# A change to a kernel

A Trainium2 kernel in raw Bass. Each change is traced through the code before it is run; then its result is given, and at the end why.

## The inputs

From the reference program:

~~~python
D_MODEL = 1024
BATCH = 1
SEQ = 256
DEPTH = 1
HEAD_DIM = 64
MIX_WIDTH = D_MODEL
ATT_HEADS = 8
GDN_HEADS = 8
ATT_WIDTH = ATT_HEADS * HEAD_DIM
GDN_WIDTH = GDN_HEADS * HEAD_DIM
MOBA_BLOCK = 256
MOBA_TOPK = 3
MOBA_QCHUNK = 32
GDN_CHUNK = 64
CONV_WIDTH = 4
D_FF = 4 * D_MODEL
REL_BUCKETS = 32
REL_MAX_EXACT = 16
REL_MAX_DIST = 128
EPS = 1e-6
IN_SIZES = [ATT_WIDTH, ATT_WIDTH, ATT_WIDTH, 3 * GDN_WIDTH, GDN_WIDTH, GDN_HEADS, GDN_HEADS]
IN_COLS = sum(IN_SIZES)
DEPTH_2 = 2
N_MIXERS = 2
HG_HEADS = 8
HG_DK = D_MODEL // HG_HEADS
HG_DV = D_MODEL // HG_HEADS
HG_KDIM = HG_HEADS * HG_DK
HG_VDIM = HG_HEADS * HG_DV
HG_CHUNK = 64
N_HGRN = (DEPTH_2 + 1) // 2
LRU_WIDTH = D_MODEL
LRU_BLOCKS = 4
LRU_BW = LRU_WIDTH // LRU_BLOCKS
LRU_C = 8.0
N_LRU = DEPTH_2 // 2
D_FF_2 = ((8 * D_MODEL // 3 + 255) // 256) * 256
_drawn_inputs = setup_inputs
def setup_inputs(seed=0):
    out = dict(first_inputs(seed))
    for name, value in second_inputs(seed + 1).items():
        if name != "x":
            out[name + "_2"] = value
    return out
def setup_inputs(seed=0):
    import zlib
    import numpy as np
    out = dict(_drawn_inputs(seed))
    spreads = {}
    factors = {'norm_mix_2': 3.694,
     'norm_ffn_2': 4.649,
     'norm_final_2': 8.067,
     'hgrn_lb_2': 8.0,
     'hgrn_norm_2': 7.008,
     'lru_conv_b_2': 14.595,
     'lru_ba_2': 64.0,
     'lru_bx_2': 62.279}
    for name, (base, spread) in spreads.items():
        noise = np.random.default_rng([zlib.crc32(name.encode()), seed]).standard_normal(out[name].shape)
        drawn = base * np.exp(spread * noise) if base else spread * noise
        out[name] = __import__('jax').numpy.asarray(drawn.astype(out[name].dtype))
    for name, factor in factors.items():
        out[name] = (out[name] * factor).astype(out[name].dtype)
    return out
~~~

## The kernel

This version passes the check below. Parts that the changes do not touch are left out, as marked.

~~~python
from contextlib import ExitStack
import numpy as np
import concourse.bass as bass
from concourse import mybir
F32 = mybir.dt.float32
F32R = mybir.dt.float32r
I32 = mybir.dt.int32
ALU = mybir.AluOpType
ACT = mybir.ActivationFunctionType
AX = mybir.AxisListType.X
P = 128
S = 256
D = 1024
KT = D // P
HD = 64
CH = 64
EPS = 1e-6
COLS = 256
NSLOT = 3
D_FF = 4096
D_FF2 = 2816
AQ, AK, AV, GQ, GK, GV, GZ, GA, GB = 0, 512, 1024, 1536, 2048, 2560, 3072, 3584, 3592
C_AQ, C_AK, C_AV, C_GQ, C_GK, C_GV, C_AB, C_Z = 0, 2, 4, 6, 8, 10, 12, 13
C_OUT = 15
C_FF = 19
FF_STEPS = D_FF // COLS
C_HF = C_FF + 2 * FF_STEPS
C_HQ, C_HV, C_HG = C_HF + 4, C_HF + 8, C_HF + 12
C_HOUT = C_HF + 16
C_FA = C_HOUT + 4
FF2_STEPS = D_FF2 // COLS
C_LU = C_FA + 3 * FF2_STEPS
C_LA, C_LX = C_LU + 4, C_LU + 5
C_LY = C_LX + 1
C_LOUT = C_LY + 4
C_FB = C_LOUT + 4
N_CHUNKS = C_FB + 3 * FF2_STEPS
VEC = {}
# ... lines 39 to 44 left out
N_VEC = _at
BIAS_W = 384
# ... lines 47 to 73 left out
def build(nc, io):
    ctx = ExitStack()
    def sb(name, shape, dt=F32):
        return ctx.enter_context(nc.sbuf_tensor(name, shape, dt))
    def sem(name):
        return ctx.enter_context(nc.semaphore(name))
    with ctx:
# ... lines 81 to 105 left out
        MIXERS = 17920
        ARENA = MIXERS + BIAS_W + 5 * S
        arena = sb("arena", [P, ARENA])
        bank = [ctx.enter_context(nc.psum_tensor(f"bank{i}", [P, 512], F32)) for i in range(8)]
        STAT = bank[3]
        bias_dram = nc.dram_tensor("bias_dram", (8, P, BIAS_W), F32, kind="Internal").ap()
        def ar(off, *dims):
            n = int(np.prod(dims))
            assert off + n <= ARENA
            v = arena[:, off:off + n]
            if len(dims) == 1:
                return v
            names = "abc"[:len(dims)]
            return v.rearrange(f"p ({' '.join(names)}) -> p {' '.join(names)}",
                               **{c: d for c, d in zip(names[1:], dims[1:])})
        bias_row = arena[0:8, MIXERS:MIXERS + BIAS_W]
        rows = arena[0:40, MIXERS + BIAS_W:ARENA].rearrange("p (a b) -> p a b", a=5)
        def vec(name, k):
            c = VEC[name] + k
            return vecs[:, c:c + 1]
        IDENT, CAUSAL, BLOCK = masks[:, 13, :], masks[:, 14, :], masks[:, 15, :]
# ... lines 127 to 129 left out
        s_whi = sem("s_whi")
# ... lines 131 to 146 left out
        def sg(name):
            if name not in named:
                named[name] = sem("m_" + name)
            return named[name]
        def up_view(w, c0):
            return w.rearrange("(k p) n -> p k n", p=P)[:, :, c0:c0 + COLS]
        def down_view(w, r0):
            return w[r0:r0 + COLS, :].rearrange("(k p) n -> p k n", p=P)
        def slot(t, n, shape):
            v = t[:, n % NSLOT, :]
            return v.rearrange("p (k n) -> p k n", k=8) if shape == "up" else \
                v.rearrange("p (k n) -> p k n", k=2)
# ... lines 159 to 175 left out
        def wait_slot_free(sp, n):
            if not isinstance(n, int) or n >= NSLOT:
                sp.wait_ge(s_wlo, n - NSLOT + 1)
        def load(sp, n, j, kind, w, c0):
            wait_slot_free(sp, n)
            if kind == "up":
                sp.dma_start(slot(raw, j, "up"), w.rearrange("(k p) n -> p k n", p=P)[:, :, bass.ds(c0, COLS)]
                             ).then_inc(s_landed[j % NSLOT], 16)
            else:
                sp.dma_start(slot(raw, j, "down"), w[bass.ds(c0, COLS), :].rearrange("(k p) n -> p k n", p=P)
                             ).then_inc(s_landed[j % NSLOT], 16)
        def landed_count(n):
            return 16 * (n // NSLOT + 1)
        def hi_part(act, n, i=None, on_pool=False):
            if on_pool:
                act.wait_ge(s_whi, n)
            d = 0 if i is None else i * 6
            act.wait_ge(s_landed[n % NSLOT], landed_count(n) + (0 if i is None else i * 32))
            if n == C_AB:
                act.wait_ge(s_ab, 16)
            if n >= NSLOT:
                act.wait_ge(s_used, n - NSLOT + 1 + d)
            if on_pool:
                nc.gpsimd.tensor_copy(w_hi[:, n % NSLOT, :], raw[:, n % NSLOT, :]).then_inc(s_whi, 1)
            else:
                nc.scalar.activation(w_hi[:, n % NSLOT, :], raw[:, n % NSLOT, :], ACT.Copy).then_inc(s_whi, 1)
        def lo_part(dve, n, i=None):
            dve.wait_ge(s_whi, n + 1 + (0 if i is None else i * 6))
            nc.vector.tensor_tensor(w_lo[:, n % NSLOT, :], raw[:, n % NSLOT, :],
                                    w_hi[:, n % NSLOT, :].bitcast(F32), ALU.subtract).then_inc(s_wlo, 1)
        AHEAD = 2
        def exists(n, i):
            return n + (6 * i if isinstance(i, int) else 0) < N_CHUNKS
        def swiglu_rounds(c):
            return (FF2_STEPS - 1) // 2 - (c == C_FB)
        def hi_ahead(act, n, i=None):
            if exists(n + AHEAD, i):
                hi_part(act, n + AHEAD, i)
        def lo_ahead(dve, n, i=None):
            if exists(n + AHEAD, i):
                lo_part(dve, n + AHEAD, i)
        def pair_mm(out, wh, wl, xh, xl, start, stop):
            nc.tensor.matmul(out, wh, xh, start=start, stop=False, skip_group_check=True)
            nc.tensor.matmul(out, wh, xl, start=False, stop=False, skip_group_check=True)
            return nc.tensor.matmul(out, wl, xh, start=False, stop=stop, skip_group_check=True)
# ... lines 221 to 233 left out
        def gemm_tok(pe, n, u, b, prod=None):
            pe.wait_ge(s_wlo, n + 1)
            if u >= 2:
                pe.wait_ge(s_free, u - 1)
            wh, wl = slot(w_hi, n, "up"), slot(w_lo, n, "up")
            for t in range(2):
                o = b[:, t * COLS:(t + 1) * COLS]
                for k in range(8):
                    xh, xl = x_hi[:, k, t * P:(t + 1) * P], x_lo[:, k, t * P:(t + 1) * P]
                    last = pair_mm(o, xh, xl, wh[:, k, :], wl[:, k, :], k == 0, k == 7)
            last.then_inc(s_used, 1)
        def gemm_down(pe, n, hslot, hcount, i=None, dh=0):
            pe.wait_ge(s_wlo, n + 1 + (0 if i is None else i * 6))
            pe.wait_ge(s_hlo, hcount + (0 if i is None else i * dh))
            wh, wl = slot(w_hi, n, "down"), slot(w_lo, n, "down")
            for k in range(2):
                for t in range(KT):
                    last = pair_mm(bank[4 + t // 2][:, (t % 2) * S:(t % 2 + 1) * S],
                                   wh[:, k, t * P:(t + 1) * P], wl[:, k, t * P:(t + 1) * P],
                                   h_hi[:, hslot, k * S:(k + 1) * S], h_lo[:, hslot, k * S:(k + 1) * S],
                                   False, True)
            last.then_inc(s_used, 1)
            return last
        def bank_of(u):
            return bank[u % 2]
        def ff_bank(j):
            return (j - 1) % 3
        def x_parts_hi(act, e, src, used, w=None, ks=range(8), version=None):
            act.wait_ge(s_used, used)
            for k in ks:
                if version is not None and k % 2 == 0:
                    act.wait_ge(s_x, 4 * (version - 1) + k // 2 + 1)
                if w is None:
                    nc.scalar.activation(x_hi[:, k, :], src[:, k, :], ACT.Copy).then_inc(s_xhi, 1)
                else:
                    nc.scalar.activation(x_hi[:, k, :], src[:, k, :], ACT.Copy,
                                         scale=vec(w[0], w[1] + k)).then_inc(s_xhi, 1)
        def x_parts_lo(dve, e, src, w=None, ks=range(8)):
            for k in ks:
                dve.wait_ge(s_xhi, 8 * e + k + 1)
                if w is None:
                    nc.vector.tensor_tensor(x_lo[:, k, :], src[:, k, :], x_hi[:, k, :].bitcast(F32),
                                            ALU.subtract).then_inc(s_xlo, 1)
                else:
                    nc.vector.scalar_tensor_tensor(x_lo[:, k, :], src[:, k, :], vec(w[0], w[1] + k),
                                                   x_hi[:, k, :].bitcast(F32), ALU.mult, ALU.subtract
                                                   ).then_inc(s_xlo, 1)
        SQ = ar(0, KT, S)
        def stat_square(act, r, src, sem_=None, before=0):
            if r:
                act.wait_ge(s_stat, r)
            for j in range(4):
                if sem_ is not None:
                    act.wait_ge(sem_, before + j + 1)
                nc.scalar.activation(SQ[:, 2 * j:2 * j + 2, :], src(j), ACT.Square).then_inc(s_sq, 1)
        def x_pair(j):
            return xT[:, 2 * j:2 * j + 2, :]
        def stat_sum(pe, r):
            if r:
                pe.wait_ge(s_sd, r)
            for k in range(KT):
                if k % 2 == 0:
                    pe.wait_ge(s_sq, 4 * r + k // 2 + 1)
                last = nc.tensor.matmul(STAT[:, 0:S], mean_mat[:, :], SQ[:, k, :], start=(k == 0), stop=(k == KT - 1))
            last.then_inc(s_stat, 1)
        def stat_sqrt(act, r):
            act.wait_ge(s_stat, r + 1)
            if r:
                act.wait_ge(s_rs, r)
            nc.scalar.activation(sd[:, :], STAT[:, 0:S], ACT.Sqrt, bias=eps_t[:, 0:1]).then_inc(s_sd, 1)
        def stat_recip(dve, r):
            dve.wait_ge(s_sd, r + 1)
            nc.vector.reciprocal(rstd[:, :], sd[:, :]).then_inc(s_rs, 1)
            dve.drain()
        rb2 = rstd[:, :].unsqueeze(1).to_broadcast([P, 2, S])
        def b2(b):
            return b[:, :].rearrange("p (a b) -> p a b", a=2)
        def barrier(eng, k):
            eng.drain().then_inc(s_bar, 1)
            eng.wait_ge(s_bar, 4 * (k + 1))
# ... lines 314 to 320 left out
        GP = ar(13312, 12, S + 3)
        HM, HN = ar(0, 8, P), ar(1024, 8, P)
# ... lines 323 to 334 left out
        R_A, R_G, R_T, R_B, R_L = range(5)
        def heads_of(g):
            return (4 * (g // 2) + g % 2, 4 * (g // 2) + g % 2 + 2)
        HX, HB, HQ, HK = ar(0, KT, S), ar(2048, KT, S), ar(4096, KT, S), ar(6144, KT, S)
        HV = ar(8192, 2, D)
        QK = [ar(10240, KT, S), ar(12288, KT, S)]
        HAT = ar(14336, 8, 2, P)
        OFF = ar(16384, 8, P)
        HXs = [HX, ar(17408, KT, S)]
        HG = shared[:, :].rearrange("p (a b) -> p a b", a=KT)
        LU = ar(0, KT, S + 3)
        UC, LY, LR, LI, LA, LE, LB = (ar(2304 + 2048 * j, KT, S) for j in range(7))
        HS = ar(0, KT, S)
        FT = ar(4096, 3, 2 * S)
        FH = ar(5632, 3, 2 * S)
        FU = ar(7168, 3, 2 * S)
        FS = ar(8704, 3, 2 * S)
        yT = ar(2048, KT, S)
        ytok = ar(4096, 2, D)
        H_GATES = FF_STEPS + FF2_STEPS
        U_W1 = 0
        U_OUT = 15
        U_FF = 19
        U_HG = U_FF + FF_STEPS
        U_HOUT = U_HG + 16
        U_FA = U_HOUT + 4
        U_LU = U_FA + 2 * FF2_STEPS
        U_LA = U_LU + 4
        U_LY = U_LA + 8
        U_LOUT = U_LY + 4
        U_FB = U_LOUT + 4
        def done(u):
            for first, c, n in ((U_W1, 0, C_FF + 1), (U_HG, C_HF, 22), (U_LU, C_LU, 4), (U_LY, C_LY, 4), (U_LOUT, C_LOUT, 6)):
                if first <= u < first + n:
                    return c + u - first + 1
            raise ValueError(u)
        def conv_weights(tap, g):
            c = VEC["conv_w"] + 12 * tap + 4 * g
            return vecs[:, c:c + 4].unsqueeze(2).to_broadcast([P, 4, S])
# ... lines 374 to 427 left out
        def _(pool):
# ... lines 429 to 449 left out
            pool.wait_ge(sg("as"), 4)
            for g, dst in enumerate((qT, kT)):
                pool.wait_ge(sg("gp"), g + 1)
                x, tap_term = GP[:, 4 * g:4 * g + 4, :], ar(1024, 4, S)
# ... lines 454 to 494 left out
                    if l == 7:
                        pool.drain()
                        nc.gpsimd.tensor_tensor(x[:, :, 0, :], x[:, :, 0, :],
                                                b[:, :, 1, CH - 1:CH].to_broadcast([P, KT, CH]), ALU.add)
                pool.drain().then_inc(sg("hXp"), 1)
            even_exponents(0)
            for l in range(8):
                if l < 7:
                    even_exponents(l + 1)
                pool.wait_ge(sg("hE"), l + 1)
                if l >= 2:
                    pool.wait_ge(sg("hS"), 4 * (l - 1))
                q, x = QK[l % 2], HXs[l % 2]
                if l < 7:
                    m = 1 << l
                    v = lambda t: t.rearrange("p k (b e m) -> p (k b) e m", e=2, m=m)
                    nc.gpsimd.tensor_tensor(v(q)[:, :, 0, :], v(HK)[:, :, 0, :], v(x)[:, :, 0, :], ALU.mult)
                else:
                    nc.gpsimd.tensor_tensor(q[:, :, 0:P], HK[:, :, 0:P], x[:, :, 0:P], ALU.mult)
                pool.drain().then_inc(sg("hQK"), 1)
            barrier(pool, 4)
            for n in range(C_LY, C_LY + 4):
                hi_part(pool, n + AHEAD, on_pool=True)
            barrier(pool, 5)
        @block.scalar
        def _(act):
            def copy(o, i):
                return nc.scalar.activation(o, i, ACT.Copy)
            act.wait_ge(s_const, 1)
            act.wait_ge(s_vec, 16)
            for n in range(AHEAD):
                hi_part(act, n)
            x_parts_hi(act, 0, xT, 0, ("pre_mix", 0), version=1)
            stat_square(act, 0, x_pair)
            hi_ahead(act, 0)
            stat_sqrt(act, 0)
            act.wait_ge(s_bias[1], 1)
            copy(bias_row[:, :], bank[4][0:8, 0:BIAS_W]).then_inc(s_bias[2], 1)
            def probabilities(hs):
                for h in hs:
                    for qt, (a, b) in enumerate(((0, 256), (256, 384))):
                        j = 2 * h + qt
                        nc.scalar.activation(Lg[:, h, a:b], Lg[:, h, a:b], ACT.Exp, bias=nmx[:, j:j + 1],
                                             accum_out=sums[:, j:j + 1])
            for n in range(1, C_Z):
                hi_ahead(act, n)
                if n == C_GK + 1:
                    act.wait_ge(sg("am"), 1)
                    probabilities(range(4))
                if n == C_GV:
                    probabilities(range(4, 8))
                    act.drain().then_inc(sg("ae"), 1)
            for g, dst in enumerate((qT, kT)):
                act.wait_ge(sg("conv"), g + 1)
                nc.scalar.activation(dst, dst, ACT.Silu).then_inc(sg("silu"), 1)
            act.drain()
            for g, dst in enumerate((qT, kT)):
                nc.scalar.activation(ar(1024 * g, 4, S), dst, ACT.Square).then_inc(sg("gsq"), 1)
            act.wait_ge(sg("ab"), 1)
# ... lines 554 to 602 left out
            barrier(act, 1)
            for n in (C_Z, C_Z + 1):
                hi_ahead(act, n)
            act.wait_ge(sg("z"), 1)
            nc.scalar.activation(zs, zs, ACT.Silu).then_inc(sg("zs"), 1)
# ... lines 608 to 623 left out
            for n in range(C_OUT, C_FF):
                hi_ahead(act, n)
            def norm_then_input(r_post, r, e, version, used, w, first):
                if r_post is not None:
                    stat_square(act, r_post, lambda j: mT[:, 2 * j:2 * j + 2, :], s_mT, 0 if r_post == 1 else 4)
                    stat_sqrt(act, r_post)
                x_parts_hi(act, e, xT, used, w, version=version)
                stat_square(act, r, x_pair)
                hi_ahead(act, first)
                stat_sqrt(act, r)
            def mlp_hi(hslot, count, i=None, d=0):
                act.wait_ge(s_h, count + (0 if i is None else i * d))
                nc.scalar.activation(h_hi[:, hslot, :], FH[:, hslot, :], ACT.Copy).then_inc(s_hhi, 1)
            norm_then_input(1, 2, 2, 2, C_FF, ("pre_mlp", 0), C_FF)
            mlp_hi(0, 1)
            with act.Fori(0, (FF_STEPS - 1) // 3) as i:
                for j in range(3):
                    n = C_FF + 1 + 2 * j
                    hi_ahead(act, n, i)
                    hi_ahead(act, n + 1, i)
                    mlp_hi((j + 1) % 3, j + 2, i, 3)
            hi_ahead(act, C_HF - 1)
            norm_then_input(3, 4, 3, 3, C_HF, ("norm_mix", 0), C_HF)
            barrier(act, 2)
            act.wait_ge(sg("lb"), 1)
            nc.scalar.activation(lbv[:, 2:4, :], lbv[:, 2:4, :], ACT.Exp).then_inc(sg("lbe"), 1)
            for n in range(C_HF + 1, C_HG):
                hi_ahead(act, n)
                if n == C_HF + 4:
                    act.wait_ge(sg("fl"), 1)
# ... lines 654 to 663 left out
            for l in range(8):
# ... lines 665 to 667 left out
                if l == 0:
                    for n in range(C_HG, C_HOUT):
                        hi_ahead(act, n)
                    act.wait_ge(sg("hg"), 1)
                    nc.scalar.activation(HG, HG, ACT.Silu).then_inc(sg("hgs"), 1)
# ... lines 673 to 690 left out
            for n in range(C_HOUT, C_FA):
                hi_ahead(act, n)
            def swiglu_act(c, e, r, version, w, step0, used):
                norm_then_input(None, r, e, version, used, w, c)
                hi_ahead(act, c + 1)
                def step(k, hslot, i=None):
                    d = 0 if i is None else i * 2
                    act.wait_ge(s_g2, k + 1 + d)
                    nc.scalar.activation(FS[:, hslot, :], FT[:, hslot, :], ACT.Silu).then_inc(s_silu, 1)
                    mlp_hi(hslot, k + FF_STEPS + 1, i, 2)
                step(step0, 0)
                def two_steps(i):
                    for j in range(2):
                        n = c + 2 + 3 * j
                        for t in range(3):
                            hi_ahead(act, n + t, i)
                        step(step0 + j + 1, (j + 1) % 2, i)
                with act.Fori(0, swiglu_rounds(c)) as i:
                    two_steps(i)
                if c == C_FB:
                    two_steps(swiglu_rounds(c))
                hi_ahead(act, c + 3 * FF2_STEPS - 1)
            swiglu_act(C_FA, 5, 5, 4, ("norm_ffn", 0), 0, C_FA)
            norm_then_input(None, 6, 6, 5, C_LU, ("norm_mix", 8), C_LU)
# ... lines 715 to 719 left out
            def gate_input_hi(j):
                act.wait_ge(sg("uc"), j + 1)
                if j == 3:
                    act.wait_ge(s_gate, 2)
                nc.scalar.activation(h_hi[:, j % 3, :].rearrange("p (a b) -> p a b", a=2),
                                     UC[:, 2 * j:2 * j + 2, :], ACT.Copy).then_inc(s_hhi, 1)
            def gate_sigmoids(b):
                for gate, (dst, vb) in enumerate(((LR, "ba"), (LI, "bx"))):
                    if b < 3:
                        act.wait_ge(s_gate, 2 * b + gate + 1)
                    else:
                        act.wait_ge(s_used, C_LA + gate + 1)
                    for t in range(2):
                        last = nc.scalar.activation(dst[:, 2 * b + t, :], b2(bank[(U_LA + gate) % 2])[:, t, :],
                                                    ACT.Sigmoid, bias=vec(vb, 2 * b + t))
                    last.then_inc(s_free, 1)
            for j in range(3):
                hi_ahead(act, C_LU + 1 + j)
                gate_input_hi(j)
            hi_ahead(act, C_LA)
            gate_sigmoids(0)
            gate_input_hi(3)
            for b in range(1, 4):
                gate_sigmoids(b)
            hi_ahead(act, C_LX)
            act.drain().then_inc(sg("ri"), 1)
            act.wait_ge(sg("spl"), 1)
            for k in range(KT):
                nc.scalar.activation(LE[:, k, :], LR[:, k, :], ACT.Tanh, scale=lbv[:, 2, k:k + 1])
            for k in range(KT):
                nc.scalar.activation(LA[:, k, :], LR[:, k, :], ACT.Exp, scale=lbv[:, 1, k:k + 1])
            act.drain()
            nc.scalar.activation(LB, LE, ACT.Ln, bias=one_t[:, 0:1])
            nc.scalar.activation(LE, LE, ACT.Sqrt, scale=2.0)
            act.drain().then_inc(sg("le"), 1)
            nc.scalar.activation(LB, LB, ACT.Exp, scale=-0.5).then_inc(sg("ab2"), 1)
            act.wait_ge(sg("ly"), 1)
            nc.scalar.activation(LY, LY, ACT.Gelu_apprx_tanh).then_inc(sg("gelu"), 1)
            act.wait_ge(s_whi, C_LOUT + 2)
            act.wait_ge(s_used, C_LOUT)
            for j in range(4):
                act.wait_ge(sg("lm"), j + 1)
                for k in (2 * j, 2 * j + 1):
                    nc.scalar.activation(x_hi[:, k, :], HS[:, k, :], ACT.Copy).then_inc(s_xhi, 1)
            for n in range(C_LOUT, C_FB):
                hi_ahead(act, n)
            swiglu_act(C_FB, 8, 7, 6, ("norm_ffn", 8), FF2_STEPS, C_FB)
            stat_square(act, 8, x_pair, s_x, 4 * 6)
            stat_sqrt(act, 8)
            act.wait_ge(sg("yt"), 1)
            for j in range(2):
                copy(ytok[:, 0, 512 * j:512 * j + 512], bank[4 + j][:, :])
            act.drain().then_inc(s_y, 1)
            barrier(act, 5)
        @block.tensor
        def _(pe):
            def feat(n, u, **kw):
                gemm_feat(pe, n, u, bank_of(u), **kw)
            pe.wait_ge(s_xin, 32)
            for k in range(KT):
                for i in range(2):
                    last = nc.tensor.transpose(bank[4 + k // 2][:, (k % 2) * S + i * P:(k % 2) * S + (i + 1) * P],
                                               xin[:, i, k * P:(k + 1) * P], IDENT)
                if k % 2:
                    last.then_inc(sg("xt"), 1)
            pe.wait_ge(s_bias[0], 32)
            pe.wait_ge(s_const, 1)
            pe.wait_ge(s_x, 1)
            nc.tensor.matmul(bank[4][0:8, 0:BIAS_W], rel[:, :], hot[:, :], start=True, stop=True
                             ).then_inc(s_bias[1], 1)
            feat(0, 0, prod=0)
            stat_sum(pe, 0)
            for n in range(1, C_AV):
                feat(n, n)
            pe.wait_ge(s_rs, 1)
            pe.wait_ge(s_bias[2], 1)
# ... lines 796 to 801 left out
            def scores(p):
                if p >= 2:
                    pe.wait_ge(sg("al"), p - 1)
                for h2 in range(2):
                    o = bank[4 + 2 * (p % 2) + h2]
                    r = slice(64 * h2, 64 * h2 + 64)
                    nc.tensor.matmul(o[:, 0:256], a_q[r, p, P:S], a_k[r, p, :], start=True, stop=True)
                    last = nc.tensor.matmul(o[:, 256:384], a_q[r, p, 0:P], a_k[r, p, 0:P], start=True, stop=True)
                last.then_inc(sg("as"), 1)
            def prob_t(p):
                if p >= 2:
                    pe.wait_ge(sg("apt"), p - 1)
                for h2 in range(2):
                    h = 2 * p + h2
                    for j in range(3):
                        last = nc.tensor.transpose(bank[4 + 2 * (p % 2) + h2][:, j * P:(j + 1) * P],
                                                   Lg[:, h, j * P:(j + 1) * P], IDENT)
                last.then_inc(sg("at"), 1)
            def weighted_values(p):
                pe.wait_ge(sg("apt"), p + 1)
                for h2 in range(2):
                    h = 2 * p + h2
                    r = slice(64 * h2, 64 * h2 + 64)
                    o = bank[3 - p // 2][r, (p % 2) * S:(p % 2 + 1) * S]
                    pt = PTs[:, p % 2, h2, :]
                    v0, v1 = a_v[:, 0, h * HD:(h + 1) * HD], a_v[:, 1, h * HD:(h + 1) * HD]
                    nc.tensor.matmul(o[:, P:S], v0, pt[:, 0:P], start=True, stop=False)
                    nc.tensor.matmul(o[:, P:S], v1, pt[:, P:2 * P], start=False, stop=True)
                    last = nc.tensor.matmul(o[:, 0:P], v0, pt[:, 2 * P:3 * P], start=True, stop=True)
                last.then_inc(sg("ao"), 1)
            pe.wait_ge(sg("aqk"), 1)
            scores(0)
            scores(1)
            feat(C_GQ, C_GQ)
            scores(2)
            scores(3)
            for n in range(C_GQ + 1, C_AB):
                feat(n, n)
            pe.wait_ge(sg("ap"), 1)
            prob_t(0)
            prob_t(1)
            gemm_feat(pe, C_AB, C_AB, bank_of(C_AB), ntiles=1)
            weighted_values(0)
            prob_t(2)
            weighted_values(1)
            prob_t(3)
            weighted_values(2)
            weighted_values(3)
            pe.wait_ge(s_small, 48)
            barrier(pe, 0)
            for g in range(2):
                pe.wait_ge(sg("gsq"), g + 1)
                for hp in range(4):
                    last = nc.tensor.matmul(bank[4 + 2 * g + hp // 2][:, (hp % 2) * S:(hp % 2 + 1) * S], BLOCK,
                                            ar(1024 * g, 4, S)[:, hp, :], start=True, stop=True)
                last.then_inc(sg("gss"), 1)
            feat(C_Z, C_Z)
            pe.wait_ge(sg("grs"), 2)
            pe.wait_ge(sg("rows"), 1)
            for i in range(2):
                t = slice(i * P, (i + 1) * P)
                nc.tensor.transpose(bank[4][:, i * 8:i * 8 + 8], rows[0:8, R_G, t], IDENT[0:8, 0:8])
                nc.tensor.transpose(bank[5][:, i * 8:i * 8 + 8], rows[32:40, R_B, t], IDENT[32:40, 32:40])
                last = nc.tensor.transpose(bank[4][:, 32 + i * 8:40 + i * 8], rows[0:8, R_L, t], IDENT[0:8, 0:8])
            last.then_inc(sg("colT"), 1)
            for hp in range(4):
                last = nc.tensor.matmul(bank[6 + hp // 2][:, (hp % 2) * S:(hp % 2 + 1) * S], sel[0:8, hp, :],
                                        rows[0:8, R_G, :], start=True, stop=True)
            last.then_inc(sg("gpair"), 1)
            feat(C_Z + 1, C_Z + 1)
            pe.wait_ge(sg("cols"), 1)
            pe.wait_ge(sg("qkn"), 1)
            for hp in range(4):
                last = nc.tensor.matmul(bank[4 + hp // 2][:, (hp % 2) * S:(hp % 2 + 1) * S], sel[32:40, hp, :],
                                        rows[32:40, R_B, :], start=True, stop=True)
            last.then_inc(sg("bpair"), 1)
            pe.wait_ge(sg("EQ"), 1)
            for w, src in enumerate((vT, kT)):
                if w:
                    pe.wait_ge(sg("tk"), 1)
                for i in range(2):
                    for hp in range(4):
                        last = nc.tensor.transpose(bank[6 + i][:, hp * P:(hp + 1) * P],
                                                   src[:, hp, i * P:(i + 1) * P], IDENT)
                last.then_inc(sg("tok"), 1)
            pe.wait_ge(sg("tk"), 2)
            pe.wait_ge(sg("kb"), 1)
            for hf in range(2):
                if hf:
                    pe.wait_ge(sg("lev"), 1)
                for g in range(2):
                    for a, h in enumerate(heads_of(2 * hf + g)):
                        last = nc.tensor.matmul(bank[4 + g][:, a * S:(a + 1) * S], sel[0:8, 4 + h, :],
                                                rows[0:8, R_G, :], start=True, stop=True)
                last.then_inc(sg("gb"), 1)
                pe.wait_ge(sg("DTx"), hf + 1)
                for g in range(2):
                    for dst, rhs in ((4 + g, kbT), (6 + g, qT)):
                        for a, h in enumerate(heads_of(2 * hf + g)):
                            r = slice(64 * (h % 2), 64 * (h % 2) + 64)
                            for i in range(2):
                                t = slice(i * P, (i + 1) * P)
                                q = 2 * a + i
                                last = nc.tensor.matmul(bank[dst][:, q * P:(q + 1) * P], kT[r, h // 2, t],
# ... lines 906 to 931 left out
                for i in range(2):
                    for g in range(2):
                        for a, h in enumerate(heads_of(2 * hf + g)):
                            q = 4 * g + 2 * a + i
                            hh = h - 4 * hf
# ... lines 937 to 943 left out
            for c in range(4):
                i, r = c // 2, slice(64 * (c % 2), 64 * (c % 2) + 64)
                t = slice(c * CH, (c + 1) * CH)
                pe.wait_ge(sg("S"), c + 1)
                for hp in range(4):
# ... lines 949 to 975 left out
            for j in range(4):
                feat(C_OUT + j, U_OUT + j, prod=1 if j == 0 else None)
            stat_sum(pe, 1)
            def open_acc(pe):
                for b in range(4, 8):
                    nc.tensor.matmul(bank[b][:, :], zeros[:, 0:P], zeros[:, :], start=True, stop=False,
                                     skip_group_check=True)
# ... lines 983 to 991 left out
            stat_sum(pe, 3)
            feat(C_HF, U_HG, prod=3)
            stat_sum(pe, 4)
            barrier(pe, 2)
            pe.drain().then_inc(s_bar, 1)
            for j in range(1, 8):
                feat(C_HF + j, U_HG + j)
            pe.wait_ge(s_rs, 5)
            for i in range(2):
# ... lines 1001 to 1005 left out
            for j in range(12, 16):
                feat(C_HF + j, U_HG + j)
            pe.wait_ge(s_bar, 16)
            for l in range(-1, 8):
# ... lines 1010 to 1012 left out
                for b in range(4):
# ... lines 1014 to 1022 left out
                    else:
                        for q in range(4):
                            h, i = 2 * b + q // 2, q % 2
                            t = slice(i * P, (i + 1) * P)
                            lhs = HK if l < 0 else QK[l % 2]
                            rhs = HQ if l < 0 else QK[l % 2]
# ... lines 1029 to 1050 left out
            for j in range(4):
                feat(C_HOUT + j, U_HOUT + j, prod=4 if j == 0 else None)
            def swiglu_pe(c, u, e, r, step0):
                for j in range(2):
                    feat(c + j, u + j, prod=e if j == 0 else None)
                    if j == 0:
                        stat_sum(pe, r)
# ... lines 1058 to 1067 left out
            swiglu_pe(C_FA, U_FA, 5, 5, 0)
            feat(C_LU, U_LU, prod=6)
            stat_sum(pe, 6)
            barrier(pe, 4)
# ... lines 1072 to 1075 left out
            for b in range(4):
                pe.wait_ge(s_hlo, H_GATES + b + 1)
                for gate in range(2):
# ... lines 1079 to 1087 left out
                    last.then_inc(s_used if b == 3 else s_gate, 1)
            pe.wait_ge(s_free, U_LY)
            for j in range(4):
                feat(C_LY + j, U_LY + j)
# ... lines 1092 to 1103 left out
        def _(dve):
            V = nc.vector
            def fence():
                dve.drain()
            def evac_scaled(u, dst):
                dve.wait_ge(s_used, done(u))
                V.tensor_tensor(dst, b2(bank_of(u)), rb2, ALU.mult).then_inc(s_free, 1)
            def evac_tok(u, dst):
                dve.wait_ge(s_used, done(u))
                for i in range(2):
                    last = V.tensor_scalar(dst[:, i, :], bank_of(u)[:, i * COLS:(i + 1) * COLS], rcol[:, i:i + 1],
                                           None, ALU.mult)
                last.then_inc(s_free, 1)
            def add_result(dve, u, j):
                dve.wait_ge(s_used, done(u))
                x = xT[:, 2 * j:2 * j + 2, :]
                V.tensor_tensor(x, x, b2(bank_of(u)), ALU.add).then_inc(s_free, 1)
# ... lines 1121 to 1137 left out
            def biased_logits(p):
                if p == 0:
                    dve.wait_ge(s_bias[3], 32)
                dve.wait_ge(sg("as"), p + 1)
                for h2 in range(2):
                    b, h = bank[4 + 2 * (p % 2) + h2], 2 * p + h2
                    V.scalar_tensor_tensor(Lg[:, h, 0:256], b[:, 0:256], HD ** -0.5, biasM[:, h, :],
                                           ALU.mult, ALU.add)
                    last = V.scalar_tensor_tensor(Lg[:, h, 256:384], b[:, 256:384], HD ** -0.5,
                                                  biasM[:, h, P:S], ALU.mult, ALU.add)
                last.then_inc(sg("al"), 1)
            def maxima():
                fence()
                mx2 = nmx.rearrange("p (h t) -> p h t", t=2)
                V.tensor_reduce(mx2[:, :, 0:1], Lg[:, :, 0:256], AX, ALU.max)
                V.tensor_reduce(mx2[:, :, 1:2], Lg[:, :, 256:384], AX, ALU.max)
                fence()
                V.tensor_scalar(nmx, nmx, -1.0, None, ALU.mult)
                dve.drain().then_inc(sg("am"), 1)
            def normalise():
                dve.wait_ge(sg("ae"), 1)
                V.reciprocal(sums, sums)
                fence()
                sm2 = sums.rearrange("p (h t) -> p h t", t=2)
                V.tensor_tensor(Lg[:, :, 0:256], Lg[:, :, 0:256], sm2[:, :, 0:1].to_broadcast([P, 8, 256]), ALU.mult)
                V.tensor_tensor(Lg[:, :, 256:384], Lg[:, :, 256:384], sm2[:, :, 1:2].to_broadcast([P, 8, P]),
                                ALU.mult)
                dve.drain().then_inc(sg("ap"), 1)
            def transposed(p):
                dve.wait_ge(sg("at"), p + 1)
                if p >= 2:
                    dve.wait_ge(sg("ao"), p - 1)
                for h2 in range(2):
                    last = V.tensor_copy(PTs[:, p % 2, h2, :], bank[4 + 2 * (p % 2) + h2][:, 0:384])
                last.then_inc(sg("apt"), 1)
# ... lines 1173 to 1255 left out
            def col64(c, i):
                return c[:, i, :].unsqueeze(2).to_broadcast([P, 8, HD])
            def h64(t):
                return t.rearrange("p (h d) -> p h d", d=HD)
# ... lines 1260 to 1357 left out
            def add_normed(r, w, e, w_next):
                stat_recip(dve, r)
                for j in range(4):
                    for k in (2 * j, 2 * j + 1):
                        V.scalar_tensor_tensor(mT[:, k, :], mT[:, k, :], vec(w, k), rstd[:, :], ALU.mult, ALU.mult)
                    fence()
                    V.tensor_tensor(x_pair(j), x_pair(j), mT[:, 2 * j:2 * j + 2, :], ALU.add).then_inc(s_x, 1)
                    if j:
                        x_parts_lo(dve, e, xT, w_next, (2 * j - 2, 2 * j - 1))
                x_parts_lo(dve, e, xT, w_next, (6, 7))
            def mlp_lo(hslot, count, i=None, d=0):
                dve.wait_ge(s_hhi, count + (0 if i is None else i * d))
                V.tensor_tensor(h_lo[:, hslot, :], FH[:, hslot, :], h_hi[:, hslot, :].bitcast(F32), ALU.subtract
                                ).then_inc(s_hlo, 1)
            def relu2(n, b, hslot, i=None):
                dve.wait_ge(s_used, n + 1 + (0 if i is None else i * 6))
                ft = FT[:, hslot, :]
                V.tensor_tensor(ft.rearrange("p (a b) -> p a b", a=2), b2(b), rb2, ALU.mult).then_inc(s_free, 1)
                fence()
                V.scalar_tensor_tensor(FH[:, hslot, :], ft, 0.0, ft, ALU.max, ALU.mult).then_inc(s_h, 1)
# ... lines 1378 to 1399 left out
            LBV, OML = lbv[:, 0, :], lbv[:, 4, :]
# ... lines 1401 to 1435 left out
            for j in range(4):
                lo_ahead(dve, C_HV + j)
                evac_tok(U_HG + 8 + j, HV[:, :, j * COLS:(j + 1) * COLS])
            barrier(dve, 3)
# ... lines 1440 to 1457 left out
            def decayed_q(l):
                dve.wait_ge(sg("hE"), l + 1)
                q, x = QK[l % 2], HXs[l % 2]
                if l < 7:
                    m = 1 << l
                    v = lambda t: t.rearrange("p k (b e m) -> p (k b) e m", e=2, m=m)
                    V.tensor_tensor(v(q)[:, :, 1, :], v(HQ)[:, :, 1, :], v(x)[:, :, 1, :], ALU.mult)
                else:
                    V.tensor_tensor(q[:, :, P:S], HQ[:, :, P:S], x[:, :, P:S], ALU.mult)
                dve.drain().then_inc(sg("hQd"), 1)
            def place(l, semname, first):
                m = (IDENT if l < 0 else masks[:, l, :]).bitcast(I32).unsqueeze(1).to_broadcast([P, 4, P])
                for b in range(4):
                    dve.wait_ge(sg(semname), first + b + 1)
                    V.copy_predicated(HAT[:, 2 * b:2 * b + 2, :, :].rearrange("p h i t -> p (h i) t"), m,
                                      bank[4 + b][:, :].rearrange("p (a b) -> p a b", a=4)).then_inc(sg("hC"), 1)
                fence()
            odd_exponents(0)
            for j in range(4):
                lo_ahead(dve, C_HG + j)
                evac_scaled(U_HG + 12 + j, HG[:, 2 * j:2 * j + 2, :])
            dve.drain().then_inc(sg("hg"), 1)
            dve.wait_ge(sg("HAT0"), 1)
# ... lines 1481 to 1489 left out
            for b in range(4):
                dve.wait_ge(sg("ho"), b + 1)
                pair = slice(2 * b, 2 * b + 2)
                V.scalar_tensor_tensor(HX[:, pair, :], b2(bank[4 + b]), vec("hg_w", 0), HG[:, pair, :],
                                       ALU.mult, ALU.mult).then_inc(sg("hog"), 1)
            fence()
            for b in range(4):
                dve.wait_ge(sg("hrs"), b // 2 + 1)
                pair = slice(2 * b, 2 * b + 2)
                V.tensor_tensor(HX[:, pair, :], HX[:, pair, :], HQ[:, pair, :], ALU.mult).then_inc(sg("hm"), 1)
                if b:
                    x_parts_lo(dve, 4, HX, None, (2 * b - 2, 2 * b - 1))
            x_parts_lo(dve, 4, HX, None, (6, 7))
            for j in range(4):
                lo_ahead(dve, C_HOUT + j)
                add_result(dve, U_HOUT + j, j)
                dve.drain().then_inc(s_x, 1)
            def swiglu_dve(c, u, e, r, w, step0):
                x_parts_lo(dve, e, xT, w)
                lo_ahead(dve, c)
                stat_recip(dve, r)
                h0 = FF_STEPS + step0 + (4 if c == C_FB else 0)
                def gate(n, uu, hslot, i=None):
                    dve.wait_ge(s_used, n + 1 + (0 if i is None else i * 6))
                    V.tensor_tensor(FT[:, hslot, :].rearrange("p (a b) -> p a b", a=2), b2(bank_of(uu)), rb2,
                                    ALU.mult).then_inc(s_free, 1)
                    dve.drain().then_inc(s_g2, 1)
                def up(n, uu, hslot, i=None):
                    dve.wait_ge(s_used, n + 1 + (0 if i is None else i * 6))
                    V.tensor_tensor(FU[:, hslot, :].rearrange("p (a b) -> p a b", a=2), b2(bank_of(uu)), rb2,
                                    ALU.mult).then_inc(s_free, 1)
                    fence()
                def hidden(k, hslot, i=None):
                    dve.wait_ge(s_silu, k + 1 + (0 if i is None else i * 2))
                    V.tensor_tensor(FH[:, hslot, :], FS[:, hslot, :], FU[:, hslot, :], ALU.mult).then_inc(s_h, 1)
                gate(c, u, 0)
                lo_ahead(dve, c + 1)
                up(c + 1, u + 1, 0)
                hidden(step0, 0)
                mlp_lo(0, h0 + 1)
                def two_steps(i):
                    for j in range(2):
                        n, uu, hs = c + 2 + 3 * j, u + 2 + 2 * j, (j + 1) % 2
                        lo_ahead(dve, n, i)
                        gate(n, uu, hs, i)
                        lo_ahead(dve, n + 1, i)
                        up(n + 1, uu + 1, hs, i)
                        hidden(step0 + j + 1, hs, i)
                        lo_ahead(dve, n + 2, i)
                        mlp_lo(hs, h0 + j + 2, i, 2)
                with dve.Fori(0, swiglu_rounds(c)) as i:
                    two_steps(i)
                if c == C_FB:
                    two_steps(swiglu_rounds(c))
                lo_ahead(dve, c + 3 * FF2_STEPS - 1)
            def add_acc(chunks, e=None, w=None):
                dve.wait_ge(s_used, chunks)
                for j in range(4):
                    V.tensor_tensor(x_pair(j), x_pair(j), b2(bank[4 + j]), ALU.add).then_inc(s_x, 1)
                    if e is not None and j:
                        x_parts_lo(dve, e, xT, w, (2 * j - 2, 2 * j - 1))
                if e is not None:
                    x_parts_lo(dve, e, xT, w, (6, 7))
            swiglu_dve(C_FA, U_FA, 5, 5, ("norm_ffn", 0), 0)
            add_acc(C_LU, 6, ("norm_mix", 8))
            lo_ahead(dve, C_LU)
            stat_recip(dve, 6)
            barrier(dve, 4)
            V.memset(LU[:, :, 0:3], 0.0)
            def gate_input_lo(j):
                dve.wait_ge(s_hhi, H_GATES + j + 1)
                V.tensor_tensor(h_lo[:, j % 3, :].rearrange("p (a b) -> p a b", a=2), UC[:, 2 * j:2 * j + 2, :],
                                h_hi[:, j % 3, :].bitcast(F32).rearrange("p (a b) -> p a b", a=2), ALU.subtract
                                ).then_inc(s_hlo, 1)
            for j in range(4):
                if j:
                    lo_ahead(dve, C_LU + j)
                evac_scaled(U_LU + j, LU[:, 2 * j:2 * j + 2, 3:3 + S])
                fence()
                for k in (2 * j, 2 * j + 1):
# ... lines 1570 to 1579 left out
            gate_input_lo(3)
            lo_ahead(dve, C_LA)
            dve.wait_ge(sg("lam"), 1)
            y, z, z2, acc = lbv[:, 3, :], lbv[:, 0, :], lbv[:, 1, :], lbv[:, 2, :]
# ... lines 1584 to 1588 left out
            fence()
            V.tensor_tensor(z2, z, z, ALU.mult)
            fence()
            V.tensor_scalar(acc, z2, 1.0 / 17, 1.0 / 15, ALU.mult, ALU.add)
            for c in (13, 11, 9, 7, 5, 3, 1):
                fence()
                V.tensor_tensor(acc, acc, z2, ALU.mult)
                fence()
                V.tensor_scalar(acc, acc, 1.0 / c, None, ALU.add)
            fence()
            V.scalar_tensor_tensor(acc, acc, 2.0, z, ALU.mult, ALU.mult)
            V.tensor_scalar(y, vecs[:, VEC["lam"]:VEC["lam"] + 8], -1.0, 0.0, ALU.mult, ALU.max)
            fence()
            V.tensor_tensor(y, y, acc, ALU.add)
            fence()
            V.tensor_scalar(lbv[:, 1, :], y, -8.0, None, ALU.mult)
            V.tensor_scalar(lbv[:, 2, :], y, 8.0, None, ALU.mult)
            dve.drain().then_inc(sg("spl"), 1)
            lo_ahead(dve, C_LX)
            dve.wait_ge(sg("ri"), 1)
            V.tensor_tensor(LI, LI, UC, ALU.mult)
            for j in range(4):
                lo_ahead(dve, C_LY + j)
                evac_scaled(U_LY + j, LY[:, 2 * j:2 * j + 2, :])
            dve.drain().then_inc(sg("ly"), 1)
            dve.wait_ge(sg("le"), 1)
            V.tensor_tensor(LI, LI, LE, ALU.mult)
            fence()
            dve.wait_ge(sg("ab2"), 1)
            def scanned_lo(j):
                for k in (2 * j, 2 * j + 1):
                    dve.wait_ge(s_xhi, 8 * 7 + k + 1)
                    V.tensor_tensor(x_lo[:, k, :], HS[:, k, :], x_hi[:, k, :].bitcast(F32), ALU.subtract
                                    ).then_inc(s_xlo, 1)
            for j in range(4):
                t = slice(2 * j, 2 * j + 2)
                V.tensor_tensor(LI[:, t, :], LI[:, t, :], LB[:, t, :], ALU.mult)
                fence()
                for k in (2 * j, 2 * j + 1):
                    V.tensor_tensor_scan(LR[:, k, :], LA[:, k, :], LI[:, k, :], 0.0, ALU.mult, ALU.add)
                fence()
                dve.wait_ge(sg("gelu"), 1)
                V.tensor_tensor(HS[:, t, :], LR[:, t, :], LY[:, t, :], ALU.mult)
                dve.drain().then_inc(sg("lm"), 1)
                if j:
                    scanned_lo(j - 1)
            scanned_lo(3)
            for j in range(4):
                lo_ahead(dve, C_LOUT + j)
                add_result(dve, U_LOUT + j, j)
                dve.drain().then_inc(s_x, 1)
            swiglu_dve(C_FB, U_FB, 8, 7, ("norm_ffn", 8), FF2_STEPS)
            add_acc(N_CHUNKS)
            stat_recip(dve, 8)
            for k in range(KT):
                V.scalar_tensor_tensor(yT[:, k, :], xT[:, k, :], vec("final", k), rstd[:, :], ALU.mult, ALU.mult
                                       ).then_inc(sg("y"), 1)
            dve.wait_ge(sg("yt"), 2)
            for j in range(2):
                V.tensor_copy(ytok[:, 1, 512 * j:512 * j + 512], bank[6 + j][:, :])
            dve.wait_ge(s_y, 1)
            dve.drain().then_inc(s_y, 1)
            barrier(dve, 5)
_WEIGHTS = ["w_in", "w_out", "w_up", "w_down", "hgrn_w_in_2", "hgrn_w_out_2", "lru_w_in_2", "lru_wa_2",
            "lru_wx_2", "lru_w_out_2", "ffn_w_in_2", "ffn_w_out_2"]
_OTHERS = ["x"]
def lay_out(inputs):
    a = {n: np.ascontiguousarray(inputs[n]) for n in _WEIGHTS + _OTHERS}
    def columns(v):
        v = np.asarray(v)
        return v.reshape(-1, P).T
# ... lines 1660 to 1670 left out
def program(nc, arrays):
    io = {n: nc.dram_tensor(f"in_{n}", a.shape, mybir.dt.from_np(a.dtype), kind="ExternalInput").ap()
          for n, a in arrays.items()}
    io["out"] = nc.dram_tensor("result", (1, S, D), F32, kind="ExternalOutput").ap()
    build(nc, io)
def kernel(**inputs):
    import concourse.bacc as bacc
    from concourse.bass_utils import run_bass_kernel_spmd
    nc = bacc.Bacc("TRN2", target_bir_lowering=False, num_devices=1)
    arrays = lay_out(inputs)
    program(nc, arrays)
    r = run_bass_kernel_spmd(nc, [{f"in_{n}": a for n, a in arrays.items()}], core_ids=[0])
    return r.results[0]["result"]
~~~

## The check

Each version is built for the chip and then run in the instruction-level simulator with its race detector on. The run must end, and the outputs must be finite and agree with the reference within bounds. A version can fail by a data race, a semaphore race, a deadlock, NaN or inf, wrong values, a read of memory that it has not written, or a refusal by the build. The simulator fills memory that was never written with NaN and refuses most reads of bytes that still belong to an earlier tile.

## Change 1, to the kernel above

~~~diff
--- before.py
+++ after.py
@@ -513,7 +513,7 @@
                     nc.gpsimd.tensor_tensor(q[:, :, 0:P], HK[:, :, 0:P], x[:, :, 0:P], ALU.mult)
                 pool.drain().then_inc(sg("hQK"), 1)
             barrier(pool, 4)
-            for n in range(C_LY, C_LY + 4):
+            for n in range(C_LY + 1, C_LY + 3):
                 hi_part(pool, n + AHEAD, on_pool=True)
             barrier(pool, 5)
         @block.scalar
@@ -742,6 +742,7 @@
             for b in range(1, 4):
                 gate_sigmoids(b)
             hi_ahead(act, C_LX)
+            hi_ahead(act, C_LY)
             act.drain().then_inc(sg("ri"), 1)
             act.wait_ge(sg("spl"), 1)
             for k in range(KT):
@@ -755,7 +756,8 @@
             nc.scalar.activation(LB, LB, ACT.Exp, scale=-0.5).then_inc(sg("ab2"), 1)
             act.wait_ge(sg("ly"), 1)
             nc.scalar.activation(LY, LY, ACT.Gelu_apprx_tanh).then_inc(sg("gelu"), 1)
-            act.wait_ge(s_whi, C_LOUT + 2)
+            act.wait_ge(s_whi, C_LOUT + 1)
+            hi_ahead(act, C_LY + 3)
             act.wait_ge(s_used, C_LOUT)
             for j in range(4):
                 act.wait_ge(sg("lm"), j + 1)
@@ -847,6 +849,7 @@
             prob_t(3)
             weighted_values(2)
             weighted_values(3)
+            feat(C_Z, C_Z)
             pe.wait_ge(s_small, 48)
             barrier(pe, 0)
             for g in range(2):
@@ -855,7 +858,7 @@
                     last = nc.tensor.matmul(bank[4 + 2 * g + hp // 2][:, (hp % 2) * S:(hp % 2 + 1) * S], BLOCK,
                                             ar(1024 * g, 4, S)[:, hp, :], start=True, stop=True)
                 last.then_inc(sg("gss"), 1)
-            feat(C_Z, C_Z)
+            feat(C_Z + 1, C_Z + 1)
             pe.wait_ge(sg("grs"), 2)
             pe.wait_ge(sg("rows"), 1)
             for i in range(2):
@@ -868,7 +871,6 @@
                 last = nc.tensor.matmul(bank[6 + hp // 2][:, (hp % 2) * S:(hp % 2 + 1) * S], sel[0:8, hp, :],
                                         rows[0:8, R_G, :], start=True, stop=True)
             last.then_inc(sg("gpair"), 1)
-            feat(C_Z + 1, C_Z + 1)
             pe.wait_ge(sg("cols"), 1)
             pe.wait_ge(sg("qkn"), 1)
             for hp in range(4):
~~~

### Trace

1. The hunks, in order.
   - Pool: the `hi_part` loop shrinks from `range(C_LY, C_LY + 4)` to `range(C_LY + 1, C_LY + 3)` (raw, w_hi, s_whi).
   - Scalar: adds `hi_ahead(act, C_LY)` before `sg("ri")`.
   - Scalar: `s_whi` wait goes from `C_LOUT + 2` to `C_LOUT + 1`, then adds `hi_ahead(act, C_LY + 3)`.
   - Tensor: `feat(C_Z, C_Z)` moves ahead of barrier 0 (bank 1).
   - Tensor: `feat(C_Z + 1, C_Z + 1)` takes the place after `gss`.
   - Tensor: the old place of that call, after `gpair`, is removed (bank 0).

2. Constants: C_FF=19, C_HF=19+32=51, C_HOUT=67, C_FA=71, C_LU=71+33=104, C_LA=108, C_LX=109, C_LY=110, C_LOUT=114, C_FB=118. Pool formerly converted chunks 112, 113, 114 and 115. It now converts n+AHEAD for n=111 and 112, so chunks 113 and 114. Scalar converts 111, then 112, and later 115. Every chunk is still converted once.

3. Chunk 112 on Scalar: is its slot free? It is slot 112%3=1, and `hi_part` waits `s_used >= 110`. The preceding `gate_sigmoids(3)` already waits `s_used` to 109 and 110, so that wait is met. Its load needs `s_wlo >= 110`, the low part of 109, which DVE makes at `lo_ahead(dve, C_LU + 3)`. The conversion can run, raising `s_whi` to 113.

4. Does moving producers between engines make `s_whi` ambiguous? Pool's first call, n=113, waits `s_whi >= 113`, hence follows 112 on Scalar. Its second waits 114. Scalar waits 115 before converting 115. The increments have one possible order, and both conversions write fp32r in SBUF, as the same helper did for other chunks. No semaphore race arises here.

5. Pool 113 needs `s_used >= 111`, and 114 needs 112: the uses of chunks 110 and 111. These come from `feat(C_LY + j, U_LY + j)` for j=0 and 1. The weights are supplied by `lo_ahead(dve, C_LU + j)`, `lo_ahead(dve, C_LA)` and `lo_ahead(dve, C_LX)`. Those reach chunks 110 and 111, so Pool proceeds.

6. Who waits for chunk 115 while Scalar holds it back? DVE runs:
   `for j in range(4): lo_ahead(dve, C_LY + j)`, then `evac_scaled(U_LY + j, ...)`, and only afterwards `dve.drain().then_inc(sg("ly"), 1)`.
   - j=0: `lo_part(112)` waits `s_whi >= 113`, met by the new Scalar call before `ri`.
   - j=1: `lo_part(113)` waits 114, met by Pool.
   - j=2: `lo_part(114)` waits 115, met by Pool once `s_used >= 112`. DVE then evacuates unit U_LY+2.
   - j=3: `lo_part(115)` waits `s_whi >= 116`.

7. Scalar's order is `act.wait_ge(sg("ly"), 1)`, Gelu, `act.wait_ge(s_whi, C_LOUT + 1)`, then `hi_ahead(act, C_LY + 3)`, which alone supplies the 116th increment. `sg("ly")` is incremented after DVE's loop. DVE therefore waits for 116 from Scalar, and Scalar waits for `ly` from DVE.

8. Can another engine supply either increment? Pool finishes 114 and enters `barrier(pool, 5)`, with `s_whi` at 115. Every later conversion on Scalar is behind the same `ly` wait. The name `sg("ly")` has its only printed increment after the loop. Neither wait can be met. In the earlier version Pool converted 115 independently of `ly`, so that path existed and has now been removed.

9. Tensor hunks: does early `feat(C_Z)` overwrite something live? Unit 13 uses bank 1; `weighted_values` writes banks 3 and 2, and `prob_t` uses banks 4 to 7. Conversion of 13 is issued at Scalar n=11, before its first barrier, with `s_used >= 11` available. The body of `gemm_feat` and the DVE evacuation and low-part calls there are left out, so the bank's `s_free` guard cannot be quoted.

10. `feat(C_Z + 1)` uses bank 0 and chunk 14. Scalar converts 14 at n=12, needing `s_used >= 12`, before the barrier. It now precedes the waits on `grs` and `rows`. The place of the matching DVE `lo_ahead` is not printed. A dependency there could only be judged from those lines; the printed lines show no conflict.

11. Ranking: the cycle in steps 6 to 8 holds on every schedule. DVE stops at `s_whi >= 116`, and Scalar at `sg("ly") >= 1`. The tensor moves show no printed fault met earlier. The forecast is a hang in the LRU section.

Verdict before the run: it deadlocks (chance of passing: 2 in 100).

### Result

The version deadlocked.

~~~text
DeadlockException: Deadlock detected!
simulate(): machine quiescent with 43 timeline(s) still parked — deadlock:
  core 0 I-1245: parked on SemWait { wait: SyncWait { sync_type: semaphore, id: 200, ant_name: Some("m_ly"), wait_mode: sem_ge_imm, wait_value: Some(1), wait_reg: None }, receive_overhead_ns: 8 }
  core 0 I-291: parked on SemWait { wait: SyncWait { sync_type: semaphore, id: 106, ant_name: Some("s_wlo"), wait_mode: sem_ge_imm, wait_value: Some(116), wait_reg: None }, receive_overhead_ns: 0 }
  core 0 I-5772: parked on SemWait { wait: SyncWait { sync_type: semaphore, id: 111, ant_name: Some("s_xlo"), wait_mode: sem_ge_imm, wait_value: Some(57), wait_reg: None }, receive_overhead_ns: 29 }
~~~

## Trying a fix

Steps 6 to 8 found this cycle. The message shows Scalar's end: `m_ly` at 1. `s_wlo` at 116 fits chunk 118's load and `s_xlo` at 57 the output product. DVE's entry is not shown. Chunk 115 must be converted before Scalar's `ly` wait; placing it there keeps Pool's share.

~~~diff
--- before.py
+++ after.py
@@ -755,8 +755,8 @@
             act.drain().then_inc(sg("le"), 1)
             nc.scalar.activation(LB, LB, ACT.Exp, scale=-0.5).then_inc(sg("ab2"), 1)
+            act.wait_ge(s_whi, C_LOUT + 1)
+            hi_ahead(act, C_LY + 3)
             act.wait_ge(sg("ly"), 1)
             nc.scalar.activation(LY, LY, ACT.Gelu_apprx_tanh).then_inc(sg("gelu"), 1)
-            act.wait_ge(s_whi, C_LOUT + 1)
-            hi_ahead(act, C_LY + 3)
             act.wait_ge(s_used, C_LOUT)
             for j in range(4):
~~~

Scalar now waits for `s_whi` at 115 and `s_used` at 113. Pool's chunk 114 and the product of chunk 112 supply them, and neither needs `ly`. DVE then gets 116 and can raise `ly`. The wait for 115 keeps the increments in one order. The remaining risk is a fault in left-out lines, such as those around the moved `feat` calls, though the run got past them to the LRU section. Chance of passing: 91 in 100.

The patched version passed the check.

The run confirms that the reordered Scalar lines complete under the check, with both moved `feat` calls kept; no hunk was tested alone, and the patched version was not run on a chip. The patch cures the fault and gives up only the place of chunk 115's conversion behind the Gelu. With chunk 115 kept on Scalar, converting it before Scalar's `ly` wait is a must only while DVE keeps its printed order: by the code, moving DVE's `lo_ahead(dve, C_LY + 3)` behind its `ly` increment would also break the cycle, though that was not run. The readings of `s_wlo` and `s_xlo` rest on left-out calls, so they are likely.

## Why change 1 failed

The deciding rule, from the code, is that an in-order stream reaches an increment only after every wait in front of it, so two streams must not each hold the other's increment behind their own wait. Before the change, Pool's separate stream kept these lines apart. A chip would hang too: the Trainium skill's page on debugging hangs names unsatisfiable semaphore waits as a cause.

The trace in hindsight. The trace's forecast was right, by the right cause. Steps 6 to 8 decided it, and they hold. Recounted: chunks 113 and 114 are on Pool, 112 and 115 on Scalar; `s_used` must reach 110 for chunk 112, 111 and 112 for Pool's two, and 113 for chunk 115, which the trace did not count. The product of chunk 112 supplies that last count without `ly`.

Steps 9 and 10 rested partly on left-out lines (`gemm_feat` and DVE's calls there). The patched version keeps both moved `feat` calls and passed, so that doubt is settled for the checker.

To carry over. When one conversion in a look-ahead pipeline moves to another engine, list the waits that precede it in its new stream and check whether any engine that supplies their increments, directly or through another engine, needs that same conversion before it can do so, down to the last loop trip.
